# A change to a kernel

A Trainium2 kernel in raw Bass. Each change is traced through the code before it is run; then its result is given, and at the end why.

## The inputs

From the reference program:

~~~python
D_MODEL = 1024
BATCH = 1
SEQ = 512
DEPTH = 2
GRID_W = 64
CTX_LEN = 256
HEAD_DIM = 64
N_HEADS_TOTAL = D_MODEL // HEAD_DIM
A_HEADS = N_HEADS_TOTAL // 2
A_KV_HEADS = A_HEADS // 4
A_REP = A_HEADS // A_KV_HEADS
B_HEADS = N_HEADS_TOTAL // 4
C_HEADS = N_HEADS_TOTAL // 4
DIFF_DIM = HEAD_DIM // 2
WIN_H_MAX = 8
WIN_W = 16
Q_BLOCK = 128
FFN_DIM = ((8 * D_MODEL // 3 + 127) // 128) * 128
ROPE_THETA = 10000.0
EPS = 1e-6
IN_SIZES = (A_HEADS * HEAD_DIM, A_KV_HEADS * HEAD_DIM, A_KV_HEADS * HEAD_DIM,
            B_HEADS * HEAD_DIM, B_HEADS * HEAD_DIM, B_HEADS * HEAD_DIM,
            C_HEADS * HEAD_DIM, C_HEADS * HEAD_DIM, C_HEADS * HEAD_DIM)
IN_COLS = A_HEADS * HEAD_DIM + 2 * A_KV_HEADS * HEAD_DIM + 3 * B_HEADS * HEAD_DIM + 3 * C_HEADS * HEAD_DIM
CHUNK = 64
QBLOCK = 128
MIX_WIDTH = D_MODEL
CONV_WIDTH = MIX_WIDTH // 4
CONV_K = 3
ATT_WIDTH = (MIX_WIDTH - CONV_WIDTH) // 2
DSA_HEADS = ATT_WIDTH // HEAD_DIM
ROPE_DIM = HEAD_DIM // 4
def setup_inputs(seed=0):
    out = dict(first_inputs(seed))
    for name, value in second_inputs(seed + 1).items():
        if name != "x":
            out[name + "_2"] = value
    return out
def setup_inputs(seed=0):
    import zlib
    import numpy as np
    out = dict(_drawn_inputs(seed))
    spreads = {}
    factors = {'b_ada': 3.048,
     'g_norm1': 8.0,
     'gq_a': 8.0,
     'gk_a': 8.0,
     'gq_b': 8.0,
     'gk_b': 8.0,
     'rpb_b': 8.0,
     'gq_c': 8.0,
     'gk_c': 8.0,
     'lambda_q1': 8.0,
     'lambda_k1': 8.0,
     'lambda_q2': 8.0,
     'lambda_k2': 6.825,
     'g_subln': 21.672,
     'g_norm2': 8.0,
     'conv_b': 8.0,
     'rel_bias_2': 3.241}
    for name, (base, spread) in spreads.items():
        noise = np.random.default_rng([zlib.crc32(name.encode()), seed]).standard_normal(out[name].shape)
        drawn = base * np.exp(spread * noise) if base else spread * noise
        out[name] = __import__('jax').numpy.asarray(drawn.astype(out[name].dtype))
    for name, factor in factors.items():
        out[name] = (out[name] * factor).astype(out[name].dtype)
    return out
~~~

## The kernel

This version passes the check below. Parts that the changes do not touch are left out, as marked.

~~~python
import math
from contextlib import ExitStack
import numpy as np
import concourse.bass as bass
from concourse import mybir
F32 = mybir.dt.float32
F32R = mybir.dt.float32r
I32 = mybir.dt.int32
ALU = mybir.AluOpType
ACT = mybir.ActivationFunctionType
AX = mybir.AxisListType
P = 128
D = 1024
KT = D // P
SEQ = 512
CTX = 256
# ... lines 17 to 19 left out
HEAD = 64
# ... lines 21 to 23 left out
FT = FFN // P
# ... lines 25 to 86 left out
GAINS = ("gq_a", "gk_a", "gq_b", "gk_b", "gq_c", "gk_c", "g_subln")
# ... lines 88 to 147 left out
TOKENS = {"x": SEQ, "c": CTX}
# ... lines 149 to 151 left out
    steps = []
# ... lines 153 to 182 left out
    before = [m for m in range(j) if m % 2 == j % 2 and ("blk" in tiles[m] or is_value(tiles[m]))]
# ... lines 184 to 209 left out
def build(nc, A, out, counts):
# ... lines 211 to 216 left out
    def mark(name, key, by=1):
        totals[name] = totals.get(name, 0) + by
        assert (name, key) not in marked, (name, key)
        marked.add((name, key))
        counts[name, key] = totals[name]
        return sems[name], by
    def at(name, key):
        if strict:
            return sems[name], counts[name, key]
        return sems[name], counts.get((name, key), 1)
    marked = set()
    strict = bool(counts)
    with ctx:
        def sb(name, shape, dt=F32, where=ctx):
            return where.enter_context(nc.sbuf_tensor(name, shape, dt))
        XT = sb("x_t", [P, KT, SEQ])
        CT = sb("ctx_t", [P, KT, CTX])
        HH = sb("h_hi", [P, KT, SEQ], F32R)
        HL = sb("h_lo", [P, KT, SEQ], F32R)
# ... lines 236 to 238 left out
        ACC = sb("acc", [P, SEQ])
        RSTD = sb("rstd", [P, SEQ])
        WORK = sb("work", [P, 4 * 768])
        PACK = sb("const_sb", [P, 8 * P + 64 + 2 + 6 + 1])
# ... lines 243 to 247 left out
        HG = sb("head_gain", [P, 2, len(GAINS)])
        LAM = sb("lam", [P, 2, 4])
        RELC = sb("rel_const", [P, 12])
        EPSC = sb("eps_cols", [P, 4])
        NMAX = sb("neg_max", [P, 4])
        BMAX = sb("bias_max", [P, 4])
# ... lines 254 to 259 stand in the diff
        WARM = sb("table_warm", [P, 16])
        PS = ctx.enter_context(nc.psum_tensor("psum", [P, 8, 512], F32))
        IDENT, FLIP, BLK64, BLK32, PAIR, HALF_D, HALF_I, CAUSAL = (PACK[:, i * P:(i + 1) * P] for i in range(8))
        WINDOW = PACK[:, 8 * P:8 * P + 64]
        FREQ = PACK[:, 8 * P + 64:8 * P + 66]
        HEAD_SCALE = PACK[:, 8 * P + 66:8 * P + 72]
        MEAN = PACK[:, 8 * P + 72:8 * P + 73]
        BLK = (BLK64, BLK32)
        SQ = [WORK[:, 512 * i:512 * i + 512] for i in range(2)]
        TMP = [WORK[:, 1024 + 512 * i:1536 + 512 * i] for i in range(2)]
# ... lines 270 to 288 left out
        QK = sb("qk_t", [P, 13, SEQ + CTX], where=ph)
# ... lines 290 to 296 left out
        GH = sb("hid_hi", [P, 2, 8, SEQ], F32R, where=ph)
# ... lines 298 to 329 left out
            sem(f"ada_in{i}")
        for name in ("w_hi", "w_lo", "w_used", "consts_in", "lam_in", "rows_in", "first_rows_in", "gains_in", "x_in", "ctx_in", "mem_in",
                     "bias_in", "rel_in", "rope_in", "tab_in", "bias2_in", "pad_written", "rel_written", "rel_flipped", "zeroed", "x_ready", "first_turned", "first_used", "ada_rows", "ada_turned", "ada_taken", "v_turned", "mem_hi_made", "mem_lo_made", "turned", "turned_taken", "param_step", "param_act",
                     "ada_done", "sq_ready", "sum_step", "stat_done", "tok_step", "tok_var", "tok_std", "tok_rstd", "tok_mean", "rstd_spread", "mean_spread",
# ... lines 334 to 341 stand in the diff
        block = ctx.enter_context(nc.Block())
        ROW_VIEWS = {"b_ada": A["b_ada"].rearrange("l (r p) -> (l r) p", p=P),
                     "conv_w": A["conv_w"].rearrange("l t (r p) -> (l t r) p", p=P),
                     "conv_b": A["conv_b"].rearrange("l (r p) -> (l r) p", p=P),
# ... lines 346 to 361 left out
        def _(sp):
            def rest_of_rows():
# ... lines 364 to 367 left out
                for i, name in enumerate(("lambda_q1", "lambda_k1", "lambda_q2", "lambda_k2")):
                    for l in range(DEPTH):
                        sp.dma_start(LAMV[:, l, i, :], A[name][l:l + 1, :].broadcast_to([P, 32])).then_inc(
# ... lines 371 to 453 left out
        def attention_plan_1(stream, layer):
            nt = TOKENS[stream] // P
            nk = SEQ + CTX if stream == "x" else CTX
            k0 = 0 if stream == "x" else SEQ
# ... lines 458 to 526 left out
        def finish_plan(S, steps, turns, groups, PTt, nt):
# ... lines 528 to 552 left out
            banks = 0
            for i in range(len(steps) + 4):
# ... lines 555 to 559 left out
                if q is not None:
# ... lines 561 to 563 left out
                    for n, a in enumerate(range(0, len(chunks), 4)):
                        u["fills"].append((banks, a, chunks[a:a + 4], ("pt_copied_act", "pt_copied_dve")[n % 2]))
                        banks += 1
                o = att["ends"].get(i - 1)
                if o is not None:
                    groups[o]["recip_bank"] = banks
                    banks += 1
# ... lines 571 to 576 stand in the diff
                    att["users"][b] = who
# ... lines 578 to 587 stand in the diff
                return RSUM[:, i % NSUM, :]
            return RSUM[:, i % NSUM:i % NSUM + 2, 0]
        def scores(att, i, lane):
            if att["wide"]:
# ... lines 592 to 594 left out
        def turn_bank(b):
            return 4 + b % 2
        def att_out(att, o, H):
            k = att["groups"][o]["tile"]
            if att["S"][0] == "att3":
# ... lines 600 to 605 stand in the diff
            return ACC[:, 0:att["nt"] * P]
        def out_bank(att, o):
            return 6 if att["one_out"] else 6 + o % 2
        @block.gpsimd
        def _(pool):
# ... lines 611 to 615 left out
            def own(name, key, ins):
                ins.then_inc(*mark(name, key))
                pool.wait_ge(*at(name, key))
# ... lines 619 to 653 left out
        def _(pe):
            def product(out_ap, lhs, rhs, nk, normed=None, amid=None, ready=None):
                for k in range(nk):
# ... lines 657 to 660 left out
                    if normed is not None:
                        pe.wait_ge(*at("h_lo_pool" if lo_on_pool(normed, k) else "h_lo", (normed, k)))
# ... lines 663 to 670 left out
            def tile_t(c, out_ap, acts, T, nk=KT, normed=None, amid=None, ready=None):
                w = weights(c)
                product(out_ap, lambda a, k: w[a][:, k, :], lambda b, k: acts[b][:, k, 0:T], nk, normed, amid, ready).then_inc(
# ... lines 674 to 696 left out
            def rms_stat(S):
                pe.wait_ge(*at("sum_step", (S, "total")))
                bank = rms_bank(S)
                if S[0] == "n1" and S[2] == 0:
                    bank = int(S[1] == "c")
                    pe.wait_ge(*at("turned_taken", ("in", 11)))
                tok_sum(ACC, TOKENS[S[1]] // P, bank, 0).then_inc(*mark("stat_done", S))
# ... lines 704 to 706 left out
            def ln_shift(ln, S):
                pe.wait_ge(*at("resid", (S, 0 if ln[0] != "ln3" else KT * (len(GROUPS_2) - 1))))
                pe.matmul(PS[:, ln_bank(ln) + 2, :], MEAN.broadcast_to([P, P]), XT[:, 0, :], start=True, stop=True).then_inc(*mark("shift_done", ln))
# ... lines 710 to 779 left out
                    return at("o_lo", (S, [g["tile"] for g in groups].index(k)))
                return ready
            def out_proj(S, cs, T, att, ln=None):
                for n in range(KT):
                    if n >= 4:
                        pe.wait_ge(*at("resid", (S, n - 4)))
# ... lines 786 to 788 left out
            def attend(att, before=(), before_turn=(), before_value=(), beside=None):
# ... lines 790 to 794 left out
                def bank_free(b):
                    if b >= 2:
                        pe.wait_ge(*at(att["users"][b - 2], (S, b - 2)))
                for i in range(len(steps) + 4):
# ... lines 799 to 816 left out
                        for signal in before_value:
                            pe.wait_ge(*signal)
                    o = att["ends"].get(i - 3)
                    if o is not None and groups[o]["diff"] is not None:
# ... lines 821 to 829 stand in the diff
                            bank_free(b)
                            for n, (lane, kt) in enumerate(chunks):
                                j, part = turned["parts"][lane]
                                if steps[j]["mix"] is None:
# ... lines 834 to 837 left out
                                m = pe.transpose(PS[:, turn_bank(b), n * P:(n + 1) * P], src[:, kt * P:(kt + 1) * P], IDENT)
                            m.then_inc(*mark("group_turned", (S, b)))
# ... lines 840 to 842 left out
                    if q is not None:
# ... lines 844 to 848 left out
                        if u["first"] and before >= 0:
                            pe.wait_ge(*at("o_step", (S, before, "scaled")))
# ... lines 851 to 864 left out
                        m.then_inc(*mark("pv_done", (S, q)))
# ... lines 866 to 869 left out
                    if o is not None:
                        b = groups[o]["recip_bank"]
                        bank_free(b)
                        for u in turns:
# ... lines 874 to 877 left out
                            if S[0] == "att3":
                                for lane in range(2):
                                    m = pe.matmul(PS[:, turn_bank(b), lane * P:(lane + 1) * P],
                                                  r[:, lane:lane + 1].broadcast_to([P, P]), IDENT, start=True, stop=True)
                            else:
                                for lane in range(2):
                                    m = pe.matmul(PS[64 * lane:64 * lane + 64, turn_bank(b), u["t"] * P:(u["t"] + 1) * P],
                                                  r[:, lane:lane + 1].broadcast_to([P, 64]), IDENT, start=True, stop=True)
                        m.then_inc(*mark("recip_turned", (S, o)))
                    for block in ada_last(S, i - 1):
                        b = att["ada_bank"][block]
# ... lines 889 to 894 stand in the diff
                for n, step in enumerate(ffn_steps(groups, parts)):
                    if step[0] == "up":
                        if up >= 4:
                            if parts == 2:
                                pe.wait_ge(*at("conv_step", (S, up - 4, "after")))
                            else:
                                pe.wait_ge(*at("mid_ready", (S, up - 4)))
                        tile_t(cs[n], PS[:, lin_bank(up), 0:T], H, T, normed=None if up else normed)
                        up += 1
                    else:
                        _, g, m = step
                        if down >= 4:
                            pe.wait_ge(*at("resid", (S, down - 4)))
# ... lines 908 to 915 left out
            def layer_norm(S, mem_tiles=None):
# ... lines 917 to 922 left out
                tok_sum(RSTD, 4, b + 3, 4).then_inc(*mark("stat_done", S))
# ... lines 924 to 938 left out
            pe.transpose(PS[:, 3, P:2 * P], PROWS[:, PCOL["c"][0] // P, :], IDENT).then_inc(*mark("turned", "first_rows"))
            pe.wait_ge(*at("turned_taken", "first_rows"))
            pe.wait_ge(*at("param_act", "silu"))
            pe.wait_ge(*at("zeroed", "banks"))
# ... lines 943 to 992 left out
            for l in range(DEPTH):
# ... lines 994 to 1024 left out
                def mem_tiles(ns):
                    for n in ns:
                        if n < 4:
                            pe.wait_ge(*at("resid", (("mix_out", l), 4 + n)))
# ... lines 1029 to 1057 left out
        def _(act):
            def split(c):
# ... lines 1060 to 1063 left out
                nc.scalar.activation(WH[:, c % NSPLIT, 0:nk, :], RAW[:, c % NRAW, 0:nk, :], ACT.Copy).then_inc(
                    *mark("w_hi", c))
            def gain_rows():
                for l in range(DEPTH):
                    for i, name in enumerate(GAINS):
# ... lines 1069 to 1071 left out
                        act.dma_start(to, A[name][l:l + 1, :].unsqueeze(1).broadcast_to([1, P // w, w])).then_inc(
# ... lines 1073 to 1081 left out
            def square(S, tile, k, ready):
# ... lines 1083 to 1085 left out
                nc.scalar.activation(SQ4[k % 4][:, 0:tile.shape[1]], tile, ACT.Square).then_inc(*mark("sq_ready", (S, k)))
            def rms_std(S):
                act.wait_ge(*at("stat_done", S))
                nc.scalar.activation(tok(S), rms_sums(S), ACT.Sqrt, bias=EPSC[:, 0:1]).then_inc(
                    *mark("tok_std", S))
            def norm(S, T, bias):
                for k in range(KT):
                    act.wait_ge(*at("norm_mid", (S, k)))
                    nc.scalar.activation(HH[:, k, 0:T], TMP[k % 2][:, 0:T], ACT.Identity, bias=bias(k)).then_inc(
                        *mark("h_hi", (S, k)))
            def project(S, tiles, cs, T, dst, off, beside=lambda i, half: None):
                n = len(tiles)
                for i in range(n + 1):
                    beside(i - 1, 0)
                    if i < n:
# ... lines 1101 to 1109 left out
                        if "blk" in t:
                            nc.scalar.activation(SQ[i % 2][:, 0:T], ps, ACT.Square).then_inc(
                                *mark("raw_squared", (S, i)))
                        to = SQ[i % 2][:, 0:T] if is_value(t) else dst[:, t["slot"], off:off + T]
                        nc.scalar.activation(to, ps, ACT.Copy, scale=t.get("scale", 1.0)).then_inc(
                            *mark("raw_copied", (S, i)))
                    j = i - 1
                    if 0 <= j < n and "blk" in tiles[j]:
# ... lines 1118 to 1120 left out
                        nc.scalar.activation(TMP[j % 2][:, 0:T], PS[:, 4 + j % 2, 0:T], ACT.Sqrt,
                                             bias=EPSC[:, 0:1], scale=1.0 / (64, 32)[tiles[j]["blk"]]).then_inc(
                                                 *mark("blk_std", (S, j)))
            def beside_residual(S, down, n, T, x, rms=None, ln=None, first=None):
                def one(k):
# ... lines 1126 to 1129 left out
                    if first is not None:
                        act.wait_ge(*at("resid", (S, down + k)))
                        nc.scalar.activation(HH[:, k, :], x[:, k, :], ACT.Copy).then_inc(*mark("h_hi", (first, k)))
# ... lines 1133 to 1147 left out
            def attend(att):
# ... lines 1149 to 1151 left out
                def copy_turned(q, fills):
                    for b, a, chunks, who in fills:
                        if who == "pt_copied_act":
                            act.wait_ge(*at("group_turned", (S, b)))
                            if q >= 2:
                                act.wait_ge(*at("pv_done", (S, q - 2)))
                            n = len(chunks) * P
                            nc.scalar.activation(PTt[:, q % 2, a * P:a * P + n], PS[:, turn_bank(b), 0:n],
                                                 ACT.Copy).then_inc(*mark("pt_copied_act", (S, b)))
                ada_rows = []
                for i in range(len(steps) + 5):
                    if S[0] == "att2" and CONV_AT <= i < CONV_AT + 2:
                        m = i - CONV_AT
                        act.wait_ge(*at("cv_step", (S[1], m, "y")))
                        nc.scalar.activation(HH[:, m, :], QK2[:, 17 + m, :], ACT.Copy).then_inc(*mark("cv_hi", (S[1], m)))
                    for block in ada_last(S, i - 1):
# ... lines 1168 to 1170 left out
                        nc.scalar.activation(AROW[:, :], PS[:, 7, :], ACT.Copy).then_inc(*mark("ada_rows", block))
# ... lines 1172 to 1177 left out
                    if i < len(steps):
                        st = steps[i]
                        for lane in range(2):
                            act.wait_ge(*at("neg_max", (S, i, lane)))
                            if st["free"][lane] is not None:
                                use, j = st["free"][lane]
                                if use == "mixed":
                                    act.wait_ge(*at("mix_step", (S, j, "mixed")))
                                else:
                                    act.wait_ge(*at("group_turned", (S, turns[j]["fills"][-1][0])))
                            nc.scalar.activation(
# ... lines 1189 to 1207 stand in the diff
                            *mark("recip_copied", (S, b)))
                    o = att["ends"].get(i - 2)
# ... lines 1210 to 1223 stand in the diff
                nc.scalar.activation(ROPE2[:, i, :], ROPE2[:, i, :], ACT.Sin).then_inc(*mark("trig_act", i))
            def ffn(S, cs, T, l, groups, parts, x, rms=None, ln=None, first=None):
                total = sum(n for _, n in groups)
                place = [(g, j) for g, (_, n) in enumerate(groups) for j in range(n)]
                downs = {}
                steps = ffn_steps(groups, parts)
                for n, step in enumerate(steps):
                    if step[0] == "down":
                        downs[step[1]] = cs[n]
                def silu(q):
                    act.wait_ge(*at("conv_step", (S, 2 * q + 1, "after")))
                    nc.scalar.activation(mid(MG, q, T), mid(MG, q, T), ACT.Silu).then_inc(
                        *mark("silu_ready", (S, q)))
                def hidden_hi(q):
                    g, j = place[q]
                    act.wait_ge(*at("prod_ready", (S, q)))
                    if g >= 2 and j == 0:
                        act.wait_ge(*at("w_used", downs[g - 2]))
                    nc.scalar.activation(GH[:, g % 2, j, 0:T], mid(MG, q, T), ACT.Copy).then_inc(
                        *mark("hid_hi", (S, q)))
                up = 0
                for n, step in enumerate(steps):
# ... lines 1246 to 1256 left out
                    if parts == 2:
                        i = part * FT + q
                        nc.scalar.activation(mid((MU, MG)[part], q, T), PS[:, lin_bank(up), 0:T], ACT.Identity,
                                             bias=prm("conv_b", l * 2 * FT + i),
                                             scale=prm("conv_w", l * 6 * FT + 2 * FT + i)).then_inc(
# ... lines 1262 to 1279 left out
            def layer_norm(S, cs=None, evict=None):
# ... lines 1281 to 1284 left out
                nc.scalar.activation(LN_STD, LN_VAR, ACT.Sqrt, bias=EPSC[:, 1:2]).then_inc(*mark("tok_std", S))
# ... lines 1286 to 1288 left out
                for k in range(KT):
# ... lines 1290 to 1293 left out
                    nc.scalar.activation(XT[:, k, :], XT[:, k, :], ACT.Identity, bias=prm(name + "_b_2", S[1] * KT + k),
                                         scale=prm(name + "_g_2", S[1] * KT + k)).then_inc(*mark("x_ready", (S, k)))
                    if S != ("ln3", DEPTH - 1):
                        act.wait_ge(*at("x_ready", (S, k)))
                        nc.scalar.activation(HH[:, k, :], XT[:, k, :], ACT.Copy).then_inc(*mark("h_hi", (S, k)))
# ... lines 1299 to 1314 left out
            def first_row(b):
# ... lines 1316 to 1318 left out
                nc.scalar.activation(FIRST_ROW, PS[:, 4 + b, :], ACT.Copy).then_inc(*mark("ada_rows", (0, b)))
# ... lines 1320 to 1336 left out
            for l in range(DEPTH):
                for s in ("c", "x"):
# ... lines 1339 to 1341 left out
                    if (s, l) == ("c", 0):
                        act.wait_ge(*at("bias_in", "rpb"))
                        act.dma_start(RPB_PAD, RPBR[:, :].unsqueeze(1).broadcast_to([120, 64, P])).then_inc(
# ... lines 1345 to 1351 left out
                for s in streams(l):
                    norm(("n2", s, l), TOKENS[s], lambda k: MOD[:, l, 24 + k, int(s == "c"):int(s == "c") + 1])
                    if l == DEPTH - 1:
# ... lines 1355 to 1358 left out
                        act.dma_start(POSI, A["positions_2"][0:1, :].broadcast_to([P, SEQ])).then_inc(
# ... lines 1360 to 1412 left out
        def _(dve):
            def own(name, key, ins):
                ins.then_inc(*mark(name, key))
                dve.wait_ge(*at(name, key))
            def lo(name, key, out_ap, full, hi):
                nc.vector.tensor_tensor(out_ap, full, hi.bitcast(F32), ALU.subtract).then_inc(*mark(name, key))
# ... lines 1419 to 1425 left out
            def rms_rstd(S):
                dve.wait_ge(*at("tok_std", S))
                nc.vector.reciprocal(tok(S), tok(S)).then_inc(*mark("tok_rstd", S))
# ... lines 1429 to 1436 left out
            def norm(S, src, T, gain, bias):
                dve.wait_ge(*at("rstd_spread", S))
                for k in range(KT + 1):
                    if k < KT:
                        if k >= 2:
                            dve.wait_ge(*at("h_lo", (S, k - 2)))
                        nc.vector.scalar_tensor_tensor(TMP[k % 2][:, 0:T], src[:, k, 0:T], gain(k), PS[:, 7, 0:T],
                                                       ALU.mult, ALU.mult).then_inc(*mark("norm_mid", (S, k)))
                    if k:
                        j = k - 1
                        dve.wait_ge(*at("h_hi", (S, j)))
                        nc.vector.scalar_tensor_tensor(HL[:, j, 0:T], TMP[j % 2][:, 0:T], bias(j),
                                                       HH[:, j, 0:T].bitcast(F32), ALU.add, ALU.subtract).then_inc(
                                                           *mark("h_lo", (S, j)))
            def project(S, tiles, cs, T, dst, off, tables, v_dst, beside=lambda i, half: None):
                n = len(tiles)
                rotated = []
                for i in range(n + 2):
                    beside(i - 1, 0)
                    j = i - 1
                    if 0 <= j < n and "blk" in tiles[j]:
# ... lines 1458 to 1463 left out
                        nc.vector.scalar_tensor_tensor(q, q, HG[:, S[2], t["gain"]:t["gain"] + 1], r, ALU.mult,
                                                       ALU.mult).then_inc(*mark("qk_step", (S, j, "norm")))
                    j = i - 2
                    if 0 <= j < n and tiles[j]["kind"] == "qk" and tiles[j]["rope"] is not None:
# ... lines 1468 to 1477 left out
                        nc.vector.tensor_tensor(r, PS[:, 6 + j % 2, 0:T], tables[:, t["rope"] + 1, 0:T], ALU.mult).then_inc(
# ... lines 1479 to 1487 left out
            def residual(S, n, c, ps, k, T, x, gate, scale, prev=None):
                dve.wait_ge(*at("w_used", c))
                if prev is not None:
                    dve.wait_ge(*at("resid", prev))
# ... lines 1492 to 1495 left out
                i.then_inc(*mark("resid", (S, n)))
            def beside_residual(S, n, k, T, x, rms=None, ln=None, first=None):
# ... lines 1498 to 1508 left out
                dve.wait_ge(*at("resid", (S, n)))
# ... lines 1510 to 1523 left out
            def attend(att):
# ... lines 1525 to 1527 left out
                for i in range(len(steps) + 5):
# ... lines 1529 to 1540 left out
                    if i < len(steps):
                        st = steps[i]
                        for lane in range(2):
# ... lines 1544 to 1547 left out
                            for n, (a, b, bias) in enumerate(st["adds"][lane]):
# ... lines 1549 to 1554 left out
                                else:
                                    own("bias_step", (S, i, lane, n), nc.vector.tensor_tensor_reduce(
                                        ps[:, a:b], ps[:, a:b], bias, 1.0, TAKEN, ALU.add, ALU.max, BMAX[:, c:c + 1]))
                                    free = [b, st["nk"]] if a == 0 else [0, a]
                            if free[0] == free[1]:
                                nc.vector.tensor_scalar(NMAX[:, c:c + 1], BMAX[:, c:c + 1], -1.0, None, ALU.mult).then_inc(
                                    *mark("neg_max", (S, i, lane)))
                                continue
                            rest = nc.vector.tensor_reduce(NMAX[:, c:c + 1], ps[:, free[0]:free[1]], AX.X, ALU.max, negate=True)
                            if free[1] - free[0] == st["nk"]:
                                rest.then_inc(*mark("neg_max", (S, i, lane)))
                            else:
# ... lines 1567 to 1572 stand in the diff
                            if who == "pt_copied_dve":
                                dve.wait_ge(*at("group_turned", (S, b)))
                                if q >= 2:
                                    dve.wait_ge(*at("pv_done", (S, q - 2)))
                                n = len(chunks) * P
                                nc.vector.tensor_copy(PTt[:, q % 2, a * P:a * P + n], PS[:, turn_bank(b), 0:n]).then_inc(
                                    *mark("pt_copied_dve", (S, b)))
                    j = i if att["wide"] else i - 1
                    if 0 <= j < len(steps):
                        st = steps[j]
                        dve.wait_ge(*at("exp_done", (S, j, 1)))
                        nc.vector.reciprocal(RSUM[:, j % NSUM, :], SUMS[:, j % NSUM, :]).then_inc(*mark("sum_recip", (S, j)))
                        if st["mix"] is not None:
                            p0, p1 = (prob[slot][:, 0:st["nk"]] for slot in st["slots"])
                            dve.wait_ge(*at("sum_recip", (S, j)))
                            own("mix_step", (S, j, "coef"),
                                nc.vector.tensor_scalar(COEF[:, 1:2], SUMS[:, j % NSUM, 0:1], RSUM[:, j % NSUM, 1:2],
                                                        LAM[:, st["mix"], 2:3], ALU.mult, ALU.mult))
                            own("mix_step", (S, j, "mixed"),
                                nc.vector.scalar_tensor_tensor(p1, p1, COEF[:, 1:2], p0, ALU.mult, ALU.add))
                    o = att["ends"].get(i - 3)
                    if o is not None and groups[o]["diff"] is None:
                        dve.wait_ge(*at("o_hi", (S, o)))
                        lo("o_lo", (S, o), att_out(att, o, HL), att_scaled(att), att_out(att, o, HH))
                    o = att["ends"].get(i - 2)
                    if o is not None:
# ... lines 1599 to 1605 stand in the diff
                            ins = nc.vector.tensor_tensor(ACC[:, :].rearrange("p (a b c) -> p a b c", a=2, b=2),
# ... lines 1607 to 1626 stand in the diff
                        own("ada_taken", (S, b), take_mod(block[0], 4 * block[1], 4 * block[1] + 4, PS[:, turn_bank(b), 0:8]))
            def angle(i):
                if i == 0:
                    dve.wait_ge(*at("tab_in", "pos"))
                    own("trig_step", "float", nc.vector.tensor_copy(ACC[:, :], POSI))
                shift = 0.0 if i % 2 else math.pi / 2
                r, turns = ROPE2[:, i, :], WORK[:, 2048:2560]
                own("trig_step", (i, "angle"), nc.vector.tensor_scalar(RSTD[:, :], ACC[:, :], FREQ[:, i // 2:i // 2 + 1],
                                                                      None, ALU.mult))
                own("trig_step", (i, "turns"), nc.vector.tensor_scalar(turns, RSTD[:, :], shift, 1.0 / (2 * math.pi),
                                                                      ALU.add, ALU.mult))
# ... lines 1638 to 1644 left out
            def ffn(S, cs, T, l, groups, parts, x, gate, rms=None, ln=None, first=None, before_last=None):
                total = sum(n for _, n in groups)
                place = [(g, j) for g, (_, n) in enumerate(groups) for j in range(n)]
                def product(q):
                    if parts == 2:
                        dve.wait_ge(*at("silu_ready", (S, q)))
                        nc.vector.tensor_tensor(mid(MG, q, T), mid(MG, q, T), mid(MU, q, T),
                                                ALU.mult).then_inc(*mark("prod_ready", (S, q)))
                    else:
                        dve.wait_ge(*at("mid_ready", (S, q)))
                        if q >= mids(T):
                            dve.wait_ge(*at("hid_lo", (S, q - mids(T))))
                        nc.vector.tensor_tensor(mid(MG, q, T), mid(MU, q, T), mid(MU, q, T),
                                                ALU.mult).then_inc(*mark("prod_ready", (S, q)))
                def hidden_lo(q):
                    g, j = place[q]
                    dve.wait_ge(*at("hid_hi", (S, q)))
                    lo("hid_lo", (S, q), GL[:, g % 2, j, 0:T], mid(MG, q, T), GH[:, g % 2, j, 0:T])
                up = down = 0
                for n, step in enumerate(ffn_steps(groups, parts)):
# ... lines 1665 to 1683 left out
                    if parts == 2:
# ... lines 1685 to 1687 left out
                        dve.wait_ge(*at("mid_ready", (S, up)))
                        own("conv_step", (S, up, "before"), nc.vector.scalar_tensor_tensor(
                            m[:, 1:T], ps[:, 0:T - 1], prm("conv_w", i), m[:, 1:T], ALU.mult, ALU.add))
                        nc.vector.scalar_tensor_tensor(
                            m[:, 0:T - 1], ps[:, 1:T], prm("conv_w", i + 4 * FT), m[:, 0:T - 1],
                            ALU.mult, ALU.add).then_inc(*mark("conv_step", (S, up, "after")))
# ... lines 1694 to 1709 left out
            def layer_norm(S):
# ... lines 1711 to 1717 left out
                nc.vector.tensor_tensor(LN_SHIFT, LN_MEAN, LN_STD, ALU.mult).then_inc(*mark("tok_mean", S))
# ... lines 1719 to 1735 left out
            nc.vector.memset(PS[:, 4:8, :], 0.0).then_inc(*mark("zeroed", "banks"))
            nc.vector.memset(EPSC[:, 0:1], EPS).then_inc(*mark("zeroed", "eps"))
            nc.vector.memset(EPSC[:, 1:2], LN_EPS).then_inc(*mark("zeroed", "ln_eps"))
# ... lines 1739 to 1763 left out
            def lam_ends():
                dve.wait_ge(*at("param_act", "lam_exp"))
                for l in range(DEPTH):
# ... lines 1767 to 1771 left out
                    nc.vector.tensor_scalar(HG[:, l, 6:7], prm("gains", l * len(GAINS) + 6), 1.0 - lam_init, None,
                                            ALU.mult).then_inc(*mark("param_step", ("g_sub", l)))
# ... lines 1774 to 1797 left out
            for l in range(DEPTH):
                for s in ("c", "x"):
# ... lines 1800 to 1809 left out
                    nt = TOKENS[s] // P
# ... lines 1811 to 1831 left out
            for l in range(DEPTH):
                def beside(step, half):
# ... lines 1834 to 1846 left out
                    for n in index_logits(step, half):
# ... lines 1848 to 1852 left out
                        if h == 0:
                            ins = nc.vector.tensor_scalar(sc, TMP[n % 2][:, 0:nk], w, None, ALU.mult)
                        else:
                            ins = nc.vector.scalar_tensor_tensor(sc, TMP[n % 2][:, 0:nk], w, sc, ALU.mult, ALU.add)
# ... lines 1857 to 1912 left out
~~~

## The check

Each version is built for the chip and then run in the instruction-level simulator with its race detector on. The run must end, and the outputs must be finite and agree with the reference within bounds. A version can fail by a data race, a semaphore race, a deadlock, NaN or inf, wrong values, a read of memory that it has not written, or a refusal by the build. The simulator fills memory that was never written with NaN and refuses most reads of bytes that still belong to an earlier tile.

## Change 1, to the kernel above

~~~diff
--- before.py
+++ after.py
@@ -254,6 +254,7 @@
         SUMS = sb("prob_sums", [P, NSUM, 2])
         RSUM = sb("recip_sums", [P, NSUM, 2])
         COEF = sb("diff_coef", [P, 4])
+        SUBS = sb("sub_stats", [P, 2, 8])
         TOP8 = sb("top8", [P, 8])
         IW = sb("idx_weights", [P, 4, 8])
         TOK = sb("tok_stats", [P, 11, 4])
@@ -334,8 +335,8 @@
                      "shift_done", "shifted", "norm_step", "norm_mid", "h_hi", "h_lo", "h_lo_pool",
                      "lin_done", "raw_copied", "raw_squared", "v_copied", "blk_done", "blk_std", "qk_step",
                      "rot_done", "rope_step", "scores_done", "bias_step", "neg_max", "exp_done", "mix_step", "sum_recip", "recip_turned", "recip_copied",
-                     "group_turned", "pt_copied_act", "pt_copied_dve", "pv_done", "o_step", "o_squared", "sub_sum",
-                     "sub_std", "o_hi", "o_lo", "resid", "mid_ready", "conv_step", "silu_ready", "prod_ready", "hid_hi",
+                     "group_turned", "pt_copied_act", "pt_copied_dve", "pv_done", "o_step", "o_squared", "sub_sum", "sub_taken", "sub_rstd", "sub_spread",
+                     "sub_std", "sub_normed", "o_hi", "o_lo", "resid", "mid_ready", "conv_step", "silu_ready", "prod_ready", "hid_hi",
                      "hid_lo", "down_done", "trig_step", "trig_act", "idx_done", "idx_relu", "idx_step",
                      "cv_step", "cv_hi", "cv_lo", "out_turned", "out_copied", "out_stored"):
             sem(name)
@@ -571,6 +572,9 @@
                 for block in ada_last(S, i - 1):
                     att["ada_bank"][block] = banks
                     banks += 1
+                for o in spread_at(att, i):
+                    groups[o]["spread_bank"] = banks
+                    banks += 1
             att["users"] = {}
             for u in turns:
                 for b, _, _, who in u["fills"]:
@@ -578,10 +582,16 @@
             for g in groups:
                 att["users"][g["recip_bank"]] = "recip_copied"
                 if g["diff"] is not None:
-                    att["users"][g["bank"]] = "sub_std"
+                    att["users"][g["bank"]] = "sub_taken"
+                    att["users"][g["spread_bank"]] = "sub_normed"
             for b in att["ada_bank"].values():
                 att["users"][b] = "ada_taken"
             return att
+        def spread_at(att, i):
+            diff = [o for o, g in enumerate(att["groups"]) if g["diff"] is not None]
+            return [o for n, o in enumerate(diff) if i == len(att["steps"]) + 2 * n]
+        def sub_stats(att, o):
+            return SUBS[:, o % 2, 0:2 * att["nt"]]
         def recip_columns(att, u):
             (i, a), (j, _) = u["parts"]
             if i == j:
@@ -600,6 +610,9 @@
                 t = att["turns"][att["groups"][o]["turn"]]["t"]
                 return H[:, k:k + 4, t * P:(t + 1) * P]
             return H[:, k, 0:att["nt"] * P]
+        def diff_out(att, o):
+            k0 = 0 if att["S"][1] == "x" else SEQ
+            return QK[:, 3 + att["groups"][o]["tile"], k0:k0 + att["nt"] * P]
         def att_scaled(att):
             if att["S"][0] == "att3":
                 return ACC[:, :].rearrange("p (k c) -> p k c", c=P)
@@ -821,9 +834,10 @@
                         b = groups[o]["bank"]
                         pe.wait_ge(*at("o_squared", (S, o)))
                         bank_free(b)
-                        w = att["nt"] * P
-                        pe.matmul(PS[:, turn_bank(b), 0:w], BLK64, RSTD[:, 0:w], start=True, stop=True).then_inc(
-                            *mark("sub_sum", (S, o)))
+                        for t in range(att["nt"]):
+                            m = pe.matmul(PS[:, turn_bank(b), 2 * t:2 * t + 2], RSTD[:, t * P:(t + 1) * P], BLK64[:, 0:P:64],
+                                          start=True, stop=True)
+                        m.then_inc(*mark("sub_sum", (S, o)))
                     turned = turns[att["after"][i - 1]] if i - 1 in att["after"] else None
                     def turn(fills):
                         for b, a, chunks, _ in fills:
@@ -889,6 +903,17 @@
                         pe.wait_ge(*at("ada_rows", block))
                         bank_free(b)
                         ada_turn(AROW, lambda n: PS[:, turn_bank(b), 2 * n:2 * n + 2]).then_inc(*mark("ada_turned", block))
+                    for o in spread_at(att, i):
+                        b = groups[o]["spread_bank"]
+                        pe.wait_ge(*at("sub_rstd", (S, o)))
+                        bank_free(b)
+                        r = sub_stats(att, o)
+                        for t in range(att["nt"]):
+                            for lane in range(2):
+                                m = pe.matmul(PS[64 * lane:64 * lane + 64, turn_bank(b), t * P:(t + 1) * P],
+                                              r[:, 2 * t + lane:2 * t + lane + 1].broadcast_to([P, 64]), IDENT,
+                                              start=True, stop=True)
+                        m.then_inc(*mark("sub_spread", (S, o)))
             def ffn(S, cs, T, groups, parts, normed, ln=None, before_last=None):
                 up = 0
                 down = 0
@@ -1189,19 +1214,19 @@
                                 prob[st["slots"][lane]][:, 0:st["nk"]], scores(att, i, lane)[:, 0:st["nk"]],
                                 ACT.Exp, bias=NMAX[:, (2 * i + lane) % 4:(2 * i + lane) % 4 + 1],
                                 accum_out=SUMS[:, i % NSUM, lane:lane + 1]).then_inc(*mark("exp_done", (S, i, lane)))
-                    o = att["ends"].get(i - 3)
-                    if o is not None and groups[o]["diff"] is not None:
-                        act.wait_ge(*at("sub_sum", (S, o)))
-                        nc.scalar.activation(RSTD[:, 0:w], PS[:, turn_bank(groups[o]["bank"]), 0:w], ACT.Sqrt,
-                                             bias=EPSC[:, 0:1], scale=1.0 / HEAD).then_inc(
-                                                 *mark("sub_std", (S, groups[o]["bank"])))
+                    for o in spread_at(att, i):
+                        act.wait_ge(*at("sub_taken", (S, groups[o]["bank"])))
+                        nc.scalar.activation(sub_stats(att, o), sub_stats(att, o), ACT.Sqrt, bias=EPSC[:, 0:1],
+                                             scale=1.0 / HEAD).then_inc(*mark("sub_std", (S, o)))
                     if q is not None:
                         copy_turned(q, turns[q]["fills"][1:])
                     o = att["ends"].get(i - 1)
                     if o is not None:
                         act.wait_ge(*at("recip_turned", (S, o)))
-                        if o:
-                            act.wait_ge(*at("o_step", (S, o - 1, "scaled" if groups[o - 1]["diff"] is None else "normed")))
+                        if o and groups[o - 1]["diff"] is None:
+                            act.wait_ge(*at("o_step", (S, o - 1, "scaled")))
+                        elif o:
+                            act.wait_ge(*at("sub_sum", (S, o - 1)))
                         b = groups[o]["recip_bank"]
                         n = 2 * P if S[0] == "att3" else w
                         nc.scalar.activation(RSTD[:, 0:n], PS[:, turn_bank(b), 0:n], ACT.Copy).then_inc(
@@ -1210,14 +1235,13 @@
                     if o is not None:
                         act.wait_ge(*at("o_step", (S, o, "scaled")))
                         if groups[o]["diff"] is not None:
-                            nc.scalar.activation(RSTD[:, 0:w], ACC[:, 0:w], ACT.Square).then_inc(*mark("o_squared", (S, o)))
+                            nc.scalar.activation(RSTD[:, 0:w], diff_out(att, o), ACT.Square).then_inc(*mark("o_squared", (S, o)))
                         else:
                             nc.scalar.activation(att_out(att, o, HH), att_scaled(att), ACT.Copy).then_inc(
                                 *mark("o_hi", (S, o)))
-                    o = att["ends"].get(i - 4)
-                    if o is not None and groups[o]["diff"] is not None:
-                        act.wait_ge(*at("o_step", (S, o, "normed")))
-                        nc.scalar.activation(HH[:, groups[o]["tile"], 0:w], ACC[:, 0:w], ACT.Copy).then_inc(
+                    for o in spread_at(att, i - 1):
+                        act.wait_ge(*at("sub_normed", (S, groups[o]["spread_bank"])))
+                        nc.scalar.activation(HH[:, groups[o]["tile"], 0:w], diff_out(att, o), ACT.Copy).then_inc(
                             *mark("o_hi", (S, o)))
             def sine(i):
                 act.wait_ge(*at("trig_step", (i, "max")))
@@ -1567,6 +1591,12 @@
                                 own("bias_step", (S, i, lane, "rest"), rest)
                                 nc.vector.scalar_tensor_tensor(NMAX[:, c:c + 1], BMAX[:, c:c + 1], -1.0, NMAX[:, c:c + 1],
                                                                ALU.mult, ALU.min).then_inc(*mark("neg_max", (S, i, lane)))
+                    o = att["ends"].get(i - 3)
+                    if o is not None and groups[o]["diff"] is not None:
+                        b = groups[o]["bank"]
+                        dve.wait_ge(*at("sub_sum", (S, o)))
+                        nc.vector.tensor_copy(sub_stats(att, o), PS[:, turn_bank(b), 0:2 * att["nt"]]).then_inc(
+                            *mark("sub_taken", (S, b)))
                     q = att["after"].get(i - 1)
                     if q is not None:
                         for b, a, chunks, who in turns[q]["fills"]:
@@ -1599,7 +1629,7 @@
                         g = groups[o]
                         dve.wait_ge(*at("pv_done", (S, g["turn"])))
                         dve.wait_ge(*at("recip_copied", (S, g["recip_bank"])))
-                        if o:
+                        if o and g["diff"] is None:
                             dve.wait_ge(*at("o_lo", (S, o - 1)))
                         if S[0] == "att3":
                             r = RSTD[:, 0:2 * P].rearrange("p (a c) -> p a c", a=2).unsqueeze(2).broadcast_to([P, 2, 2, P])
@@ -1607,20 +1637,21 @@
                                                           PS[:, out_bank(att, o), :].rearrange("p (a b c) -> p a b c", a=2, b=2),
                                                           r, ALU.mult)
                         else:
-                            ins = nc.vector.tensor_tensor(ACC[:, 0:w], PS[:, out_bank(att, o), 0:w], RSTD[:, 0:w], ALU.mult)
+                            ins = nc.vector.tensor_tensor(att_scaled(att) if g["diff"] is None else diff_out(att, o),
+                                                          PS[:, out_bank(att, o), 0:w], RSTD[:, 0:w], ALU.mult)
                         ins.then_inc(*mark("o_step", (S, o, "scaled")))
-                    o = att["ends"].get(i - 3)
-                    if o is not None and groups[o]["diff"] is not None:
-                        dve.wait_ge(*at("sub_std", (S, groups[o]["bank"])))
-                        own("o_step", (S, o, "rstd"), nc.vector.reciprocal(RSTD[:, 0:w], RSTD[:, 0:w]))
-                        l = groups[o]["diff"]
-                        nc.vector.scalar_tensor_tensor(ACC[:, 0:w], ACC[:, 0:w], HG[:, l, 6:7], RSTD[:, 0:w],
-                                                       ALU.mult, ALU.mult).then_inc(*mark("o_step", (S, o, "normed")))
-                    o = att["ends"].get(i - 4)
-                    if o is not None and groups[o]["diff"] is not None:
+                    for o in spread_at(att, i - 1):
                         dve.wait_ge(*at("o_hi", (S, o)))
                         k = groups[o]["tile"]
-                        lo("o_lo", (S, o), HL[:, k, 0:w], ACC[:, 0:w], HH[:, k, 0:w])
+                        lo("o_lo", (S, o), HL[:, k, 0:w], diff_out(att, o), HH[:, k, 0:w])
+                    for o in spread_at(att, i):
+                        dve.wait_ge(*at("sub_std", (S, o)))
+                        nc.vector.reciprocal(sub_stats(att, o), sub_stats(att, o)).then_inc(*mark("sub_rstd", (S, o)))
+                        dve.wait_ge(*at("sub_spread", (S, o)))
+                        l = groups[o]["diff"]
+                        nc.vector.scalar_tensor_tensor(diff_out(att, o), diff_out(att, o), HG[:, l, 6:7],
+                                                       PS[:, turn_bank(groups[o]["spread_bank"]), 0:w], ALU.mult,
+                                                       ALU.mult).then_inc(*mark("sub_normed", (S, groups[o]["spread_bank"])))
                     for block in ada_last(S, i - 1):
                         b = att["ada_bank"][block]
                         dve.wait_ge(*at("ada_turned", block))
~~~

### Trace

1. Hunks in order.
 - Buffers: `SUBS` [P, 2, 8] fp32, 64 bytes per partition.
 - Names: `sub_taken`, `sub_rstd`, `sub_spread`, `sub_normed`.
 - `finish_plan`: a `spread_bank` number after the ada banks of an iteration; users of `g["bank"]` and `spread_bank` become `sub_taken` and `sub_normed`.
 - Helpers: `spread_at`, `sub_stats`, `diff_out` (`QK[:, 3 + tile, ...]`).
 - PE: `sub_sum` becomes two columns per token tile; a spread matmul is added at the end of an iteration.
 - ACT: Sqrt moves to `spread_at(att, i)` on `SUBS`; the recip copy waits for `sub_sum`; Square and `o_hi` use `diff_out`.
 - DVE: copy to `SUBS`; scaled output to `diff_out`; `o_lo`, reciprocal and final scaling follow `spread_at`.

2. Do the new names exist when called? `spread_at` is defined after `finish_plan`, inside the same function. From `return att` through `out_bank` to `@block.gpsimd` no plan call is printed, and a call before `finish_plan` would already fail. The name is bound by the time engine bodies run. `att["groups"]` is used elsewhere; the line that puts `steps` into `att` is left out, though `attend` takes its steps from `att`.

3. New matmul: `PS[:, turn_bank(b), 2 * t:2 * t + 2]`, stationary `RSTD[:, t*P:(t+1)*P]`, moving `BLK64[:, 0:P:64]`. Out[token, lane] is the sum over partitions of squares times block column 0 or 64, the two 64-row head sums. For x, nt = 4 gives columns 0..7; for c, nt = 2 gives 0..3; both fit the 8 columns of `SUBS`. Each matmul has `start=True`; the Trainium skill's PSUM page says that clears bits over the bank but not data. No group accumulates across them, so earlier columns survive. `Sqrt` keeps `scale=1.0 / HEAD`, so the statistic is the old one.

4. Spread: `r[:, 2*t+lane : +1].broadcast_to([P, 64])` against `IDENT` gives r[token] on 64 rows, at partitions 0 or 64. It fills all of 0:w in one bank (512 fp32 at most). Lane 0 lands on rows 0-63, the first head, as in the recip matmul. The final `scalar_tensor_tensor` has one PSUM tensor, one SBUF tensor and an SBUF column: legal for VectorE. The other new DVE instructions are a PSUM-to-SBUF copy and an in-place reciprocal, both legal.

5. Does `diff_out` destroy live data? C has 4 heads, so two diff tiles. With tiles A 0-3, B 4-5, C 6-7, the slots are 9 and 10. QK has 13 slots: A q 4 and k 1, B q 2 and k 2, C q 2 and k 2. In that order 9 and 10 are C's query slots, for the same two heads as the output tile. The slot assignment itself is left out. The columns are the stream's own queries (0:512, or 512:768 for c), while other streams read only keys there. The first write waits `pv_done` for the group's last turn. That follows the transposes, exps and scores of the group, so the query reads are finished.

6. When does each event run, with L steps and e the group's end? PE recip at e+1, DVE scaled and ACT Square at e+2, PE `sub_sum` and DVE `sub_taken` at e+3. Spread for the two diff groups is at i = L and L+2. Is `sub_sum` early enough? Group 2 ending at e = L-1 gives `sub_sum` at L+2, and PE issues it before the spread of the same iteration. Group 1 ends several steps earlier: four for c (2 heads × 2 tiles), eight for x, with one mixed head per step. If e could be L, `sub_sum` would fall at L+3 and the spread at L+2 would wait for ever. The lines that fill `ends` are left out; the old ranges `len(steps) + 4` and `+ 5` would accommodate e = L, but do not show that it occurs.

7. Tail at i = L. ACT does `sub_std` for group 1, whose `sub_taken` was issued earlier; DVE takes the reciprocal, then waits `sub_spread`. PE reaches spread after recip of group 2. That recip needs `sum_recip`, which DVE issues before its spread block. `bank_free` needs the user two numbers back, here a fill copied by ACT, or by DVE before its spread block. Does ACT wait on anything behind DVE's block? `copy_turned` needs PE fills, and the recip copy needs `recip_turned` and `sub_sum` of group 1. Both precede PE's spread. No cycle. At L+1 ACT squares group 2 (DVE scaled precedes `o_lo` there), then writes `o_hi` of group 1. At L+2 `sub_taken`, `sub_std`, `sub_rstd`, `sub_spread` and `sub_normed` run in line; L+3 does `o_hi` and `o_lo`, inside the ranges of ACT and DVE.

8. Does a non-diff group follow a diff one? `if o and g["diff"] is None: wait o_lo(o - 1)` would then block, since that `o_lo` is now at L+1 or later. Group order is left out; `.index(k)` in the readiness function allows an order other than tile order. The spread schedule fits diff groups last. With those as consecutive o, `o % 2` also separates their `SUBS` halves.

9. Buffer hazards. RSTD: Square of o-1 is read by PE `sub_sum`; the next recip copy waits `sub_sum`. For the next attention's o = 0 there is no wait, but ACT has already waited `sub_taken`, which follows `sub_sum`. ACC: diff groups no longer touch it, and the last plain group's `o_lo` waited `o_hi`. `SUBS`: DVE copy, ACT Sqrt, DVE reciprocal and PE read are linked by `sub_taken`, `sub_std`, `sub_rstd`. DVE's in-place scaling of `diff_out` follows Square through `o_squared`, `sub_sum` and the rest. `o_lo` reads `diff_out` after `o_hi`, which waited `sub_normed`, so the same-engine read is covered.

10. Banks. PE order is sub_sum, fills, recip, ada, spread, and the plan assigns spread last as well. User keys are (S, bank) for `sub_taken` and `sub_normed`, matching `bank_free`. At L+2 the last two banks are `sub_sum` and spread; the next PE use after an attention goes through an output projection that waits `o_lo`, which follows `sub_normed`. Each new semaphore is raised by one engine. The removed "normed" key has no printed waiter left.

11. Weighing. Values, operands and orderings close on printed lines. The open risk is the timing of the last diff group's end, together with group order: either would give a deadlock. The L+2n schedule exactly meets e = L-1, the natural end of the last step. The riskiest new access is the overwrite of C's queries in QK, closed by `dve.wait_ge(*at("pv_done", (S, g["turn"])))`. The forecast is a pass, with a deadlock as the main alternative.

Verdict before the run: it passes the check (chance of passing: 75 in 100).

### Result

The version passed the check.

## Why change 1 passed

A near version deadlocked:

~~~text
DeadlockException: Deadlock detected!
simulate(): machine quiescent with 17 timeline(s) still parked — deadlock:
  core 0 I-1611: parked on SemWait { wait: SyncWait { sync_type: semaphore, id: 107, ant_name: Some("w_hi"), wait_mode: sem_ge_imm, wait_value: Some(37), wait_reg: None }, receive_overhead_ns: 35 }
  core 0 I-24675: parked on SemWait { wait: SyncWait { sync_type: semaphore, id: 175, ant_name: Some("group_turned"), wait_mode: sem_ge_imm, wait_value: Some(87), wait_reg: None }, receive_overhead_ns: 4 }
[cut]
~~~

From that version to this one:

~~~diff
--- before.py
+++ after.py
@@ -1592,4 +1592,10 @@
                                 nc.vector.scalar_tensor_tensor(NMAX[:, c:c + 1], BMAX[:, c:c + 1], -1.0, NMAX[:, c:c + 1],
                                                                ALU.mult, ALU.min).then_inc(*mark("neg_max", (S, i, lane)))
+                    o = att["ends"].get(i - 3)
+                    if o is not None and groups[o]["diff"] is not None:
+                        b = groups[o]["bank"]
+                        dve.wait_ge(*at("sub_sum", (S, o)))
+                        nc.vector.tensor_copy(sub_stats(att, o), PS[:, turn_bank(b), 0:2 * att["nt"]]).then_inc(
+                            *mark("sub_taken", (S, b)))
                     q = att["after"].get(i - 1)
                     if q is not None:
@@ -1635,10 +1641,4 @@
                                                           PS[:, out_bank(att, o), 0:w], RSTD[:, 0:w], ALU.mult)
                         ins.then_inc(*mark("o_step", (S, o, "scaled")))
-                    o = att["ends"].get(i - 3)
-                    if o is not None and groups[o]["diff"] is not None:
-                        b = groups[o]["bank"]
-                        dve.wait_ge(*at("sub_sum", (S, o)))
-                        nc.vector.tensor_copy(sub_stats(att, o), PS[:, turn_bank(b), 0:2 * att["nt"]]).then_inc(
-                            *mark("sub_taken", (S, b)))
                     for o in spread_at(att, i - 1):
                         dve.wait_ge(*at("o_hi", (S, o)))
~~~

The easiest place to break is the statistic's bank. PE writes the sums to `g["bank"]`, then `turn(fills)` takes following bank numbers, two banks alternating by `4 + b % 2`. With the bank numbered just ahead of the fills (its assignment is not printed), that is b, then b+1 for ACT and b+2 for DVE. Before filling b+2, `bank_free` waits for `att["users"][b]`, now `"sub_taken"`, which DVE raises.

In the passing version DVE reads the bank out, raising `sub_taken`, before the `pt_copied_dve` loop of the same iteration; `sub_sum` itself needs no later DVE work of that iteration.

The near version put the same copy after that loop and after the scaled output. DVE then waits `group_turned` for b+2, PE waits `sub_taken` of b, and neither can proceed. The message fits: I-24675 is parked on `group_turned` at 87. The message names no engine, so this is DVE's fill copy or an ACT wait for a fill behind the same stalled PE. The `w_hi` wait is likely downstream. PE's wait on `sub_taken` is in the cut part, if listed. The rule, from the code: an engine must not wait for a fill whose bank is freed only by its own later instruction. The old user `sub_std` was raised by ACT, and ahead of `copy_turned(q, turns[q]["fills"][1:])`.

On a chip. No chip run of this version is shown, and a pass in the simulator leaves that open.

The trace in hindsight. The forecast was right, but the place that could break most easily was not traced. Step 7 walked only the tail from i = L; step 10 lists "sub_sum, fills, recip, ada, spread" and checks keys, without asking which engine frees the statistic's bank before DVE's fill copy. Steps 6 and 7 take group 1's `sub_taken` as simply issued earlier. Step 11's "Values, operands and orderings close on printed lines" claims too much: this ordering was not traced, and it rests on a bank number whose assignment is not printed. Recounted: slots 9 and 10 for C's queries, 64 bytes for `SUBS`, 8 columns for nt = 4, spreads at L and L+2. The pass settles the doubts of steps 6 and 8 about group ends and order, in the simulator. Steps 2, 5, 6, 8 and step 10's claim about the output projection rested partly on left-out lines.

To carry over. When a change moves the release of a rotating PSUM bank to another engine, check that this engine issues the release before any of its own waits for a later fill that needs that bank.
